# Hybrid block: gated linear recurrence, windowed attention, squared-ReLU MLP, RMS norms

A Trainium2 kernel in Tile, and a series of changes to it. Each change is traced through the code, then its result is given.

The kernel splits every large matmul operand into a rounded F32R part `hi` and a residual `lo`, and sums three partial products. The first phase projects the 256 tokens, runs the recurrence and the attention with pools `hpool` and `bpool`, and joins both branches under sigmoid gates into `mT`. The second phase opens `mpool`, `spool` and `ps_k`: `w_out` gives the residual rows `h1`, and the MLP then runs in four quarters of `FF`. In each quarter `gemm_s` computes the up projection, four of its 16 k-tiles with seven block products, four of which use `combos` of `hT`, and `gemm2` adds the down projection into `h1`. In this phase weights arrive on the sync queue into rotating `rt` slots and are split by ScalarE and VectorE into `wh` and `wl`; tracked data dependencies and the slot counts of each tag order all of it.

## The kernel

This version passes the check below.

~~~python
from contextlib import ExitStack
import concourse.bass as bass
import concourse.tile as tile
from concourse import mybir
from concourse._compat import with_exitstack
from concourse.masks import make_identity
F32 = mybir.dt.float32
F32R = mybir.dt.float32r
I32 = mybir.dt.int32
AF = mybir.ActivationFunctionType
ALU = mybir.AluOpType
AX = mybir.AxisListType
PSUM = bass.MemoryType.PSUM
P = 128
T = 256
NM = T // P
D = 2048
KD = D // P
FF = 8192
NC = 512
CH = 64
EPS = 1e-6
HG = 1024
DK = 128
NH = 4
NEG = -1e30
LN_MIN = 2.0 ** -64
C_HQ, C_HF, C_AQ, C_AK, C_GA, C_GB = 0, HG, 2 * HG, 3 * HG, 4 * HG, 4 * HG + D
C_HI, C_HG, C_AV = 0, HG, 2 * HG
def bc(ap, pos, n):
    dims = [list(d) for d in ap.ap]
    dims.insert(pos, [0, n])
    return bass.AP(tensor=ap.tensor, offset=ap.offset, ap=dims)
def rev(ap):
    (p, n), (step, size) = ap.ap
    return bass.AP(tensor=ap.tensor, offset=ap.offset + (size - 1) * step, ap=[[p, n], [-step, size]])
@with_exitstack
def tile_hybrid_block(
    ctx: ExitStack,
    tc: tile.TileContext,
    x, x_t, cols, w_in_t, w_in_n, hg_norm_w, rel_bias, w_branch_a, w_branch_b,
    w_out, w_up, w_down, norm_final_w, out,
):
    nc = tc.nc
    x, out = x[0], out[0]
    rel_bias = rel_bias[0]
    const = ctx.enter_context(tc.tile_pool(name="const", bufs=1))
    apool = ctx.enter_context(tc.tile_pool(name="apool", bufs=8))
    small = ctx.enter_context(tc.tile_pool(name="small", bufs=4))
    wpool_cm = tc.tile_pool(name="wpool", bufs=1)
    wpool = wpool_cm.__enter__()
    ps_cms = [tc.tile_pool(name=n, bufs=2, space=PSUM) for n in ("ps_acc", "ps_tp", "ps_sm")]
    ps_acc, ps_tp, ps_sm = [cm.__enter__() for cm in ps_cms]
    vt = const.tile([P, 48], F32, name="vt")
    nc.scalar.dma_start(vt, cols)
    wmix, wmlp = vt[:, 0:16], vt[:, 16:32]
    ident = const.tile([P, P], F32, name="ident")
    make_identity(nc, ident)
    ones = const.tile([P, 1], F32, name="ones")
    nc.gpsimd.memset(ones, 1.0)
    warm = const.tile([P, P], F32, name="warm")
    ps_warm = ps_sm.tile([P, P], F32, name="ps_warm", tag="sm")
    with tc.high_priority(offset=10000):
        nc.vector.memset(warm, 0.0)
        for _ in range(12):
            nc.tensor.matmul(ps_warm, warm, warm, start=True, stop=True)
    mhalf = const.tile([P, 32], F32, name="mhalf")
    nc.gpsimd.memset(mhalf[:, 0:4], -0.5)
    room = small.tile([P, 8], F32, name="room", tag="room", bufs=1)
    nc.gpsimd.memset(room, 0.0)
    def split(hi, lo, src, copy=None):
        (copy or nc.scalar.copy)(hi, src)
        nc.vector.tensor_tensor(lo, src, hi.bitcast(F32), op=ALU.subtract)
    def rsqrt(dst, ssq, n, width):
        ms = small.tile([P, width], F32, name="ms", tag=f"ms{width}")
        nc.vector.tensor_scalar(ms, ssq, 1.0 / n, EPS, op0=ALU.mult, op1=ALU.add)
        nc.gpsimd.tensor_tensor(dst, ms, mhalf[:, :width], op=ALU.pow)
    def new_act(what):
        return apool.tile([P, 4, 2, T], F32R, name=f"act_{what}", tag="act")
    def transpose4(src, what):
        tp = ps_tp.tile([P, 4, P], F32, name=f"tp_{what}", tag="tp")
        for j in range(4):
            nc.tensor.transpose(tp[:, j, :], src[:, j * P:(j + 1) * P], ident)
        return tp
    def weights(w, n0, nkt, ncols, what, pieces=None, kt0=0, beside=0):
        kpr = 4 * NC // ncols
        half = kpr // 2
        pieces = list(pieces or ())
        for k0 in range(0, nkt, kpr):
            raw = wpool.tile([P, 4 * NC], F32, name=f"raw_{what}_{k0}", tag="raw", bufs=3)
            narrow = w.shape[-1] < ncols
            if narrow:
                nb, k8 = ncols // T, (kt0 + k0) % 8
                nc.sync.dma_start(raw.rearrange("p (c a n) -> p c a n", c=nb, n=T),
                                  w[n0 // T:n0 // T + nb, (kt0 + k0) // 8, :, k8:k8 + kpr, :].rearrange("c p a n -> p c a n"))
                raw = raw.rearrange("p (c a n) -> p a c n", c=nb, n=T)
            else:
                raw = raw.rearrange("p (a n) -> p a n", n=ncols)
            def load(a, n):
                (nc.scalar if k0 + a < beside else nc.sync).dma_start(raw[:, a:a + n, :], w[n0 // ncols, (kt0 + k0) // kpr, :, a:a + n, :])
            if not pieces and not narrow:
                load(0, kpr)
            for i in range(0, kpr, half):
                wh = wpool.tile([P, 2 * NC], F32R, name=f"wh_{what}_{k0 + i}", tag="wh", bufs=4)
                wl = wpool.tile([P, 2 * NC], F32R, name=f"wl_{what}_{k0 + i}", tag="wl", bufs=4)
                wh = wh.rearrange("p (a n) -> p a n", n=ncols)
                wl = wl.rearrange("p (a n) -> p a n", n=ncols)
                a = 0
                while a < half:
                    n = pieces.pop(0) if pieces else half
                    if n < half:
                        load(i + a, n)
                    with tc.high_priority(offset=2000):
                        dst = [w_[:, a:a + n].rearrange("p a (c n) -> p a c n", n=T) if narrow else w_[:, a:a + n]
                               for w_ in (wh, wl)]
                        split(*dst, raw[:, i + a:i + a + n], nc.vector.tensor_copy if n == 1 and not beside else None)
                    for j in range(a, a + n):
                        yield k0 + i + j, wh[:, j, :], wl[:, j, :]
                    a += n
    def new_acc(what):
        return ps_acc.tile([P, 2, NC], F32, name=f"acc_{what}", tag="acc")
    def gemm(lhs, w, n0, nkt, what, tail=0, kt0=0):
        acc = [new_acc(f"{what}_{m}")[:, 0, :] for m in range(NM)] if tail else new_acc(what)
        part = (lambda m: acc[m]) if tail else (lambda m: acc[:, m, :])
        def mm(m, kt, wh, wl):
            h = lhs[kt // 4][:, kt % 4, 0, m * P:(m + 1) * P]
            lo = lhs[kt // 4][:, kt % 4, 1, m * P:(m + 1) * P]
            nc.tensor.matmul(part(m), h, wh, start=kt == 0, stop=False)
            nc.tensor.matmul(part(m), h, wl, start=False, stop=False)
            nc.tensor.matmul(part(m), lo, wh, start=False, stop=kt == nkt - 1)
        held = []
        for kt, wh, wl in weights(w, n0, nkt, NC, what, kt0=kt0):
            if kt >= nkt - tail:
                held.append((kt, wh, wl))
                continue
            for m in range(NM):
                mm(m, kt, wh, wl)
        for m in range(NM):
            for a in held:
                mm(m, *a)
        return acc
    def gemm_t(rhs, w, n0, nkt, what):
        acc = new_acc(what)
        for a in weights(w, n0, nkt, T, what):
            mm_t(acc, rhs, nkt, *a)
        return acc
    def mm_t(acc, rhs, nkt, kt, wh, wl):
        r = rhs[kt // 4][:, kt % 4]
        for cb in range(2):
            c = slice(cb * P, (cb + 1) * P)
            if kt:
                nc.tensor.matmul(acc[:, cb, 0:T], wl[:, c], r[:, 0, :], start=False, stop=False)
            nc.tensor.matmul(acc[:, cb, :], wh[:, c], r.rearrange("p u t -> p (u t)"),
                             start=kt == 0, stop=kt == nkt - 1)
            if kt == 0:
                nc.tensor.matmul(acc[:, cb, 0:T], wl[:, c], r[:, 0, :], start=False, stop=False)
    def add_parts(dst, acc):
        with tc.high_priority(offset=2000):
            nc.scalar.copy(dst, acc[:, :, T:])
            nc.vector.tensor_tensor(dst, acc[:, :, 0:T], dst, op=ALU.add)
    hpool_cm = tc.tile_pool(name="hpool", bufs=1, reuse_waits="tile")
    hp = hpool_cm.__enter__()
    def h2(what, bufs=10):
        return hp.tile([P, 2, T], F32, name=what, tag="h2", bufs=bufs)
    xT = [new_act(f"x{c}") for c in range(4)]
    accs = [new_acc("hf0"), new_acc("hq0")]
    ws = [weights(w_in_t, C_HF, KD, T, "hf0", (1, 1) + (2,) * 7),
          weights(w_in_t, C_HQ, KD, T, "hq0", (1, 1) + (2,) * 7, beside=4)]
    steps = [1, 1] + [2] * (KD // 2 - 1)
    starts = [sum(steps[:i]) for i in range(len(steps))]
    xsq = small.tile([P, NM], F32, name="xsq", tag="xsq", bufs=1)
    def squares(m):
        xr = apool.tile([P, D], F32, name=f"xr{m}", tag="act")
        nc.sync.dma_start(xr, x[m * P:(m + 1) * P, :])
        nc.scalar.activation(xr, xr, AF.Square, accum_out=xsq[:, m:m + 1])
    done = [0, 0]
    for kt, n in zip(starts, steps):
        c, a = kt // 4, kt % 4
        xw = h2(f"xw{kt}")[:, :n]
        nc.sync.dma_start(xw, x_t[:, kt:kt + n, :])
        with tc.high_priority(offset=2000):
            for j in range(n):
                g, hi = wmix[:, kt + j:kt + j + 1], xT[c][:, a + j, 0, :]
                if kt < 2:
                    nc.vector.tensor_scalar(hi, xw[:, j, :], g, None, op0=ALU.mult)
                else:
                    nc.scalar.activation(hi, xw[:, j, :], AF.Copy, scale=g)
                nc.vector.scalar_tensor_tensor(xT[c][:, a + j, 1, :], xw[:, j, :], g, hi.bitcast(F32),
                                               op0=ALU.mult, op1=ALU.subtract)
        for i in range(2):
            while done[i] < kt + n:
                mm_t(accs[i], xT, KD, *next(ws[i]))
                done[i] += 1
    def rows(factors, what):
        wide = small.tile([P, NM, P], F32, name=f"wide_{what}", tag="wide", bufs=2)
        nc.vector.tensor_copy(wide, bc(factors, 2, P))
        tp = ps_tp.tile([P, NM, P], F32, name=f"tp_{what}", tag="tp")
        for m in range(NM):
            nc.tensor.transpose(tp[:, m, :], wide[:, m, :], ident)
        r = const.tile([P, T], F32, name=f"rows_{what}")
        nc.vector.tensor_copy(r, tp.rearrange("p m t -> p (m t)"))
        return r
    l0, l1 = vt[:, 32:40], vt[:, 40:48]
    lb = const.tile([P, 8], F32, name="lb")
    omlb = const.tile([P, 8], F32, name="omlb")
    lm = const.tile([P, 8], F32, name="lm")
    e01 = const.tile([P, 2, 8], F32, name="e01")
    nc.vector.tensor_tensor(lm, l0, l1, op=ALU.max)
    nc.vector.tensor_tensor(e01[:, 0, :], l0, lm, op=ALU.subtract)
    nc.vector.tensor_tensor(e01[:, 1, :], l1, lm, op=ALU.subtract)
    nc.scalar.activation(e01, e01, AF.Exp)
    nc.vector.tensor_tensor(lm, e01[:, 0, :], e01[:, 1, :], op=ALU.add)
    nc.vector.reciprocal(lm, lm)
    nc.vector.tensor_tensor(lb, e01[:, 0, :], lm, op=ALU.mult)
    nc.vector.tensor_scalar(omlb, lb, -1.0, 1.0, op0=ALU.mult, op1=ALU.add)
    def band(v, pattern, top):
        nc.gpsimd.memset(v, 1.0)
        nc.gpsimd.affine_select(v, v, pattern=pattern, compare_op=ALU.is_ge,
                                fill=0.0, base=0, channel_multiplier=1)
        nc.gpsimd.affine_select(v, v, pattern=[[-k, n] for k, n in pattern], compare_op=ALU.is_ge,
                                fill=0.0, base=top - 1, channel_multiplier=-1)
    LEVELS = (2, 8, 32)
    mask1 = const.tile([P, 64], F32, name="mask1")
    band(mask1, [[-2, 64]], 1)
    masks = const.tile([P, len(LEVELS), 192], F32, name="masks")
    for i, B in enumerate(LEVELS):
        v = masks[:, i, :].rearrange("p (n k b) -> p n k b", k=6, b=B)
        for k0, k1 in ((0, 3), (3, 5), (5, 6)):
            band(v[:, :, k0:k1, :], [[-4 * B, 32 // B], [-B, k1 - k0], [0, B]], B)
    reset = const.tile([P, 2 * T], F32, name="reset")
    nc.gpsimd.memset(reset, 1.0)
    nc.gpsimd.memset(reset.rearrange("p (c t) -> p c t", t=CH)[:, :, 0:1], 0.0)
    hgw = const.tile([P, DK], F32, name="hgw")
    nc.gpsimd.dma_start(hgw, bass.AP(tensor=hg_norm_w.tensor, offset=hg_norm_w.offset, ap=[[0, P], [1, DK]]))
    c128 = const.tile([P, 2, 4], F32, name="c128")
    nc.gpsimd.memset(c128, 1.0)
    f0, z0 = h2("f0"), h2("zq0")
    add_parts(f0, accs[0])
    add_parts(z0, accs[1])
    acc_f1 = gemm_t(xT, w_in_t, C_HF + T, KD, "hf1")
    for m in range(NM):
        squares(m)
    rstd = const.tile([P, NM], F32, name="rstd")
    rsqrt(rstd, xsq, D, NM)
    rstd_t = rows(rstd, "rstd")
    rstd8_t = const.tile([P, T], F32, name="rstd8_t")
    nc.vector.tensor_scalar(rstd8_t, rstd_t, 0.125, None, op0=ALU.mult)
    f1, z1 = h2("f1"), h2("zq1")
    add_parts(f1, acc_f1)
    add_parts(z1, gemm_t(xT, w_in_t, C_HQ + T, KD, "hq1"))
    def z_t(col, what, dst, factor, acc=None):
        add_parts(dst, acc or gemm_t(xT, w_in_t, col, KD, what))
        nc.vector.tensor_tensor(dst, dst, bc(factor, 1, 2), op=ALU.mult)
        return dst
    def hf_pair(u, f):
        nc.vector.tensor_tensor(f, f, bc(rstd_t, 1, 2), op=ALU.mult)
        nc.scalar.activation(f, f, AF.Sigmoid)
        for h in range(2):
            hh = 2 * u + h
            nc.vector.tensor_scalar(f[:, h, :], f[:, h, :], omlb[:, hh:hh + 1], lb[:, hh:hh + 1],
                                    op0=ALU.mult, op1=ALU.add)
        kk = h2(f"kk{u}")
        nc.vector.tensor_scalar(kk, f, -1.0, 1.0, op0=ALU.mult, op1=ALU.add)
        nc.vector.tensor_scalar(f, f, LN_MIN, None, op0=ALU.max)
        lg = h2(f"lg{u}")
        nc.scalar.activation(lg, f, AF.Ln)
        b = h2(f"b{u}")
        nc.vector.tensor_tensor_scan(b.rearrange("p h t -> p (h t)"), reset,
                                     lg.rearrange("p h t -> p (h t)"), 0.0, ALU.mult, ALU.add)
        return f, kk, b
    def hq_pair(u, z, g):
        nc.vector.tensor_tensor(z, z, bc(rstd_t, 1, 2), op=ALU.mult)
        s = h2(f"sq{u}")
        nc.scalar.activation(s, z, AF.Sigmoid)
        q = hp.tile([P, 2, NM, 192], F32, name=f"q{u}", tag="q", bufs=2)
        half = lambda a: a.rearrange("p h (m t) -> p h m t", t=P)
        nc.vector.scalar_tensor_tensor(q[:, :, :, 0:P], half(z), DK ** -0.5, half(s), op0=ALU.mult, op1=ALU.mult)
        odd = lambda a: a.rearrange("p h m (j u) -> p h m j u", u=2)[:, :, :, :, 1]
        for h in range(2):
            nc.vector.tensor_tensor(q[:, h, :, P:], odd(q[:, :, :, 0:P])[:, h], odd(half(g))[:, h], op=ALU.mult)
        return q
    def v_chunk(g):
        acc = gemm(xT, w_in_n, C_HI + g * NC, KD, f"hi{g}")
        vs = []
        for m in range(NM):
            v = hp.tile([P, NC], F32, name=f"v{g}{m}", tag="tok", bufs=5)
            nc.scalar.activation(v, acc[:, m, :], AF.Copy, scale=rstd[:, m:m + 1])
            vs.append(v)
        return vs
    def hg_chunk(g):
        acc = gemm(xT, w_in_n, C_HG + g * NC, KD, f"hg{g}")
        gws = []
        for m in range(NM):
            s = hp.tile([P, NC], F32, name=f"gw{g}{m}", tag="tok", bufs=5)
            nc.scalar.activation(s, acc[:, m, :], AF.Sigmoid, scale=rstd[:, m:m + 1])
            nc.vector.scalar_tensor_tensor(s, acc[:, m, :], rstd[:, m:m + 1], s, op0=ALU.mult, op1=ALU.mult)
            s3 = s.rearrange("p (h d) -> p h d", d=DK)
            nc.vector.tensor_tensor(s3, s3, bc(hgw, 1, NH), op=ALU.mult)
            gws.append(s)
        return gws
    def hgrn_scores(n, kk, b, q):
        sd = hp.tile([P, 2, NM, P], F32, name=f"sd{n}", tag="sd", bufs=2)
        for h in range(2):
            ps = ps_sm.tile([P, NM, 192], F32, name=f"ps{n}_1{h}", tag="sm")
            for m in range(NM):
                nc.tensor.matmul(ps[:, m, :], kk[:, h, m * P:(m + 1) * P], q[:, h, m, :], start=True, stop=True)
            nc.vector.tensor_tensor(sd[:, h], ps[:, :, 0:P], bc(ident, 1, NM), op=ALU.mult)
            nc.vector.copy_predicated(sd[:, h].rearrange("p m (j u) -> p m j u", u=2)[:, :, :, 1],
                                      bc(mask1.bitcast(I32), 1, NM), ps[:, :, P:])
        for i, B in enumerate(LEVELS):
            npar = 2 * T // (4 * B)
            blocks = lambda a: a.rearrange("p h t -> p (h t)").rearrange("p (n v b) -> p n v b", v=4, b=B)
            bv = blocks(b)
            end = bv[:, :, :, B - 1]
            el = hp.tile([P, npar, 4, B], F32, name=f"el{n}_{B}", tag="e", bufs=2)
            nc.vector.tensor_tensor(el, bc(end, 3, B), bv, op=ALU.subtract)
            nc.scalar.activation(el, el, AF.Exp)
            kl = hp.tile([P, npar, 4, B], F32, name=f"kl{n}_{B}", tag="kl", bufs=3)
            nc.vector.tensor_tensor(kl, blocks(kk), el, op=ALU.mult)
            er = hp.tile([P, npar, 4, B], F32, name=f"er{n}_{B}", tag="e", bufs=2)
            rr = small.tile([P, npar, 4], F32, name=f"rr{n}_{B}", tag=f"rr{B}", bufs=2)
            if B < CH // 2:
                nc.vector.tensor_tensor(er[:, :, 1:4, :], bv[:, :, 1:4, :], bc(end[:, :, 0:3], 3, B), op=ALU.subtract)
                nc.scalar.activation(er[:, :, 1:4, :], er[:, :, 1:4, :], AF.Exp)
                nc.vector.tensor_tensor(rr[:, :, 1:3], end[:, :, 1:3], end[:, :, 0:2], op=ALU.subtract)
                nc.scalar.activation(rr[:, :, 1:3], rr[:, :, 1:3], AF.Exp)
            else:
                two = lambda a, j: a.rearrange("p n (w j) b -> p n w j b", j=2)[:, :, :, j, :]
                nc.vector.tensor_tensor(two(er, 1), two(bv, 1), bc(two(bv, 0)[:, :, :, B - 1], 3, B), op=ALU.subtract)
                nc.scalar.activation(two(er, 1), two(er, 1), AF.Exp)
                nc.scalar.activation(two(er, 0), two(bv, 0), AF.Exp)
                nc.vector.tensor_copy(rr, er[:, :, :, B - 1])
            qr = hp.tile([P, npar, 6, B], F32, name=f"qr{n}_{B}", tag="qr", bufs=2)
            wide = lambda a, k: a.rearrange("p (a n) k b -> p a n (k b)", n=32 // B)[:, :, :, k]
            qv = q[:, :, :, 0:P].rearrange("p h m t -> p (h m) t").rearrange("p a (n w) -> p a n w", w=4 * B)
            nc.vector.tensor_tensor(wide(qr, slice(0, 3 * B)), qv[:, :, :, B:], wide(er, slice(B, 4 * B)), op=ALU.mult)
            nc.vector.tensor_tensor(qr[:, :, 3:5, :], qr[:, :, 1:3, :], bc(rr[:, :, 1:3], 3, B), op=ALU.mult)
            nc.vector.tensor_tensor(qr[:, :, 5, :], qr[:, :, 4, :], bc(rr[:, :, 1], 2, B), op=ALU.mult)
            klf = kl.rearrange("p n v b -> p (n v b)")
            qrf = qr.rearrange("p n k b -> p (n k b)")
            for h in range(2):
                ps = ps_sm.tile([P, NM, 192], F32, name=f"ps{n}_{B}{h}", tag="sm")
                for m in range(NM):
                    a = 2 * h + m
                    nc.tensor.matmul(ps[:, m, :], klf[:, a * P:(a + 1) * P], qrf[:, a * 192:(a + 1) * 192],
                                     start=True, stop=True)
                dst = sd[:, h].rearrange("p m (n w) -> p m n w", w=4 * B)
                src = ps.rearrange("p m (n w) -> p m n w", w=6 * B)
                mask = masks[:, i, :].rearrange("p (n w) -> p n w", w=6 * B).bitcast(I32)
                for d0, k0, k1 in ((1, 0, 3), (2, 3, 5), (3, 5, 6)):
                    k = slice(k0 * B, k1 * B)
                    nc.vector.copy_predicated(dst[:, :, :, d0 * B:], bc(mask[:, :, k], 1, NM), src[:, :, :, k])
        heads = lambda a: a.rearrange("p (h m) v b -> p h m v b", m=NM)
        r = rr.rearrange("p (h m) v -> p h m v", m=NM)
        r0, r1 = r[:, :, 0, :], r[:, :, 1, :]
        d128 = small.tile([P, 2, 4], F32, name=f"d128{n}", tag="d128", bufs=2)
        nc.vector.tensor_copy(c128[:, :, 2], r0[:, :, 3])
        nc.vector.tensor_tensor(c128[:, :, 1], r0[:, :, 2], r0[:, :, 3], op=ALU.mult)
        nc.vector.tensor_tensor(c128[:, :, 0], c128[:, :, 1], r0[:, :, 1], op=ALU.mult)
        nc.vector.tensor_copy(d128[:, :, 1], r1[:, :, 0])
        nc.vector.tensor_tensor(d128[:, :, 2], r1[:, :, 0], r1[:, :, 1], op=ALU.mult)
        nc.vector.tensor_tensor(d128[:, :, 3], d128[:, :, 2], r1[:, :, 2], op=ALU.mult)
        kc = hp.tile([P, 2, 4, 32], F32, name=f"kc{n}", tag="kc", bufs=1)
        nc.vector.tensor_tensor(kc, heads(kl)[:, :, 0], bc(c128, 3, 32), op=ALU.mult)
        ql = hp.tile([P, 2, 4, 32], F32, name=f"ql{n}", tag="ql", bufs=1)
        nc.vector.tensor_tensor(ql[:, :, 0, :], q[:, :, 1, 0:32], heads(er)[:, :, 1, 0, :], op=ALU.mult)
        nc.vector.tensor_tensor(ql[:, :, 1:4, :], heads(qr)[:, :, 1, 0:3, :], bc(d128[:, :, 1:4], 3, 32), op=ALU.mult)
        ps = ps_sm.tile([P, 2, P], F32, name=f"ps{n}_128", tag="sm")
        for h in range(2):
            nc.tensor.matmul(ps[:, h, :], kc[:, h].rearrange("p v b -> p (v b)"),
                             ql[:, h].rearrange("p v b -> p (v b)"), start=True, stop=True)
        so = hp.tile([P, 2, P], F32, name=f"so{n}", tag="so", bufs=2)
        nc.scalar.copy(so, ps)
        return sd, so
    ya = []
    def hgrn_out(g, h0, sc, vs, gws):
        sd, so = sc
        n = f"{g}{h0}"
        hi, lo = ya[g][:, :, 0, :], ya[g][:, :, 1, :]
        os = []
        for m in range(NM):
            po = ps_sm.tile([P, 2, DK], F32, name=f"po{n}{m}", tag="sm")
            for h in range(2):
                c = slice((h0 + h) * DK, (h0 + h + 1) * DK)
                if m:
                    nc.tensor.matmul(po[:, h, :], so[:, h, :], vs[0][:, c], start=True, stop=False)
                nc.tensor.matmul(po[:, h, :], sd[:, h, m, :], vs[m][:, c], start=m == 0, stop=True)
            o = hp.tile([P, 2, DK], F32, name=f"o{n}{m}", tag="o", bufs=4)
            sq = hp.tile([P, 2, DK], F32, name=f"osq{n}{m}", tag="osq", bufs=1)
            s2 = small.tile([P, 2], F32, name=f"os{n}{m}", tag="os")
            nc.scalar.activation(sq, po, AF.Square)
            nc.vector.tensor_reduce(s2, sq, axis=AX.X, op=ALU.add)
            ro = small.tile([P, 2], F32, name=f"ro{n}{m}", tag="ro")
            rsqrt(ro, s2, DK, 2)
            for h in range(2):
                c = slice((h0 + h) * DK, (h0 + h + 1) * DK)
                nc.vector.scalar_tensor_tensor(o[:, h, :], po[:, h, :], ro[:, h:h + 1], gws[m][:, c],
                                               op0=ALU.mult, op1=ALU.mult)
            os.append(o)
        def finish():
            for m in range(NM):
                tp = ps_tp.tile([P, 2, P], F32, name=f"tpo{n}{m}", tag="tp")
                for h in range(2):
                    nc.tensor.transpose(tp[:, h, :], os[m][:, h, :], ident)
                split(hi[:, h0:h0 + 2, m * P:(m + 1) * P], lo[:, h0:h0 + 2, m * P:(m + 1) * P], tp)
        return finish
    def fq(u):
        if u == 0:
            f, z = f0, z0
        elif u == 1:
            f, z = f1, z1
        else:
            f, z = h2(f"f{u}"), h2(f"zq{u}")
            add_parts(f, gemm_t(xT, w_in_t, C_HF + u * T, KD, f"hf{u}"))
            add_parts(z, gemm_t(xT, w_in_t, C_HQ + u * T, KD, f"hq{u}"))
        g, kk, b = hf_pair(u, f)
        return kk, b, hq_pair(u, z, g)
    out0 = out1 = None
    for g in range(2):
        ya.append(new_act(f"ya{g}"))
        u = 2 * g
        a0 = fq(u)
        if out1:
            out1()
        a1 = fq(u + 1)
        vs = v_chunk(g)
        s0 = hgrn_scores(u, *a0)
        gws = hg_chunk(g)
        s1 = hgrn_scores(u + 1, *a1)
        out0 = hgrn_out(g, 0, s0, vs, gws)
        def out1(g=g, s1=s1, vs=vs, gws=gws, out0=out0):
            finish = hgrn_out(g, 2, s1, vs, gws)
            out0()
            finish()
    acc_q0 = gemm_t(xT, w_in_t, C_AQ, KD, "aq00")
    out1()
    hpool_cm.__exit__(None, None, None)
    bpool_cm = tc.tile_pool(name="bpool", bufs=1, reuse_waits="tile")
    bp = bpool_cm.__enter__()
    yb = []
    def qk_chunk(col, what, factor, acc=None):
        return z_t(col, what, bp.tile([P, 2, T], F32, name=f"{what}T", tag="qk", bufs=6), factor, acc)
    def attn_head(g, j, pr, qT, kT):
        hd = g * 8 + 2 * pr + j
        r = slice(64 * j, 64 * j + 64)
        bias = bp.tile([P, T], F32, name=f"bias{hd}", tag="bias", bufs=3)
        rb = rel_bias[hd]
        nc.gpsimd.dma_start(bias, bass.AP(tensor=rb.tensor, offset=rb.offset + P + 1, ap=[[1, P], [1, T]]))
        nc.gpsimd.memset(bias[0:CH, 0:CH], NEG)
        ps = ps_sm.tile([P, 3 * P], F32, name=f"s{hd}", tag="sm")
        nc.tensor.matmul(ps[:, 0:P], qT[r, 0:P], kT[r, 0:P], start=True, stop=True)
        nc.tensor.matmul(ps[:, P:], qT[r, P:T], kT[r, :], start=True, stop=True)
        s = bp.tile([P, 3 * P], F32, name=f"sb{hd}", tag="s", bufs=2)
        nc.vector.tensor_tensor(s[:, 0:P], ps[:, 0:P], rev(bias[:, 0:P]), op=ALU.add)
        nc.vector.tensor_tensor(s[:, P:], ps[:, P:], rev(bias), op=ALU.add)
        mx = small.tile([P, 2], F32, name=f"mx{hd}", tag="mx")
        nc.vector.tensor_reduce(mx[:, 0:1], s[:, 0:P], axis=AX.X, op=ALU.max, negate=True)
        nc.vector.tensor_reduce(mx[:, 1:2], s[:, P:], axis=AX.X, op=ALU.max, negate=True)
        sums = small.tile([P, 2], F32, name=f"sum{hd}", tag="sums")
        nc.scalar.activation(s[:, 0:P], s[:, 0:P], AF.Exp, bias=mx[:, 0:1], accum_out=sums[:, 0:1])
        nc.scalar.activation(s[:, P:], s[:, P:], AF.Exp, bias=mx[:, 1:2], accum_out=sums[:, 1:2])
        rs = small.tile([P, 2], F32, name=f"rs{hd}", tag="rs")
        nc.vector.reciprocal(rs, sums)
        tp = ps_tp.tile([P, 3, P], F32, name=f"tpp{hd}", tag="tp")
        for i in range(3):
            nc.tensor.transpose(tp[:, i, :], s[:, i * P:(i + 1) * P], ident)
        pt = bp.tile([P, 3, P], F32, name=f"pt{hd}", tag="pt", bufs=4)
        nc.scalar.copy(pt, tp)
        return pt, rs
    def attn_values(g, pr, hds, vs):
        hi, lo = yb[g][:, :, 0, :], yb[g][:, :, 1, :]
        po = ps_sm.tile([P, NM, 2, 64], F32, name=f"pa{g}{pr}", tag="sm")
        for j, (pt, rs) in enumerate(hds):
            c = slice(P * pr + 64 * j, P * pr + 64 * j + 64)
            nc.tensor.matmul(po[:, 0, j, :], pt[:, 0, :], vs[0][:, c], start=True, stop=True)
            nc.tensor.matmul(po[:, 1, j, :], pt[:, 1, :], vs[0][:, c], start=True, stop=False)
            nc.tensor.matmul(po[:, 1, j, :], pt[:, 2, :], vs[1][:, c], start=False, stop=True)
        o = bp.tile([P, NM, 2, 64], F32, name=f"oa{g}{pr}", tag="oa", bufs=2)
        for j, (pt, rs) in enumerate(hds):
            for m in range(NM):
                nc.vector.tensor_scalar(o[:, m, j, :], po[:, m, j, :], rs[:, m:m + 1], None, op0=ALU.mult)
        def finish():
            tp = ps_tp.tile([P, NM, P], F32, name=f"tpa{g}{pr}", tag="tp")
            for m in range(NM):
                nc.tensor.transpose(tp[:, m, :], o[:, m].rearrange("p j d -> p (j d)"), ident)
            split(hi[:, pr, :], lo[:, pr, :], tp.rearrange("p m t -> p (m t)"))
        return finish
    def gate_chunk(col, what):
        acc = gemm(xT, w_in_t, col, KD, what)
        gate = []
        for m in range(NM):
            s = bp.tile([P, NC], F32, name=f"gate_{what}{m}", tag="gate", bufs=16)
            nc.scalar.activation(s, acc[:, m, :], AF.Sigmoid, scale=rstd[:, m:m + 1])
            gate.append(s)
        return gate
    for g in range(2):
        qT = [qk_chunk(C_AQ + g * NC + i * T, f"aq{g}{i}", rstd8_t, None if g or i else acc_q0) for i in range(2)]
        kT = [qk_chunk(C_AK + g * NC + i * T, f"ak{g}{i}", rstd_t) for i in range(2)]
        acc = gemm(xT, w_in_n, C_AV + g * NC, KD, f"av{g}")
        vs = []
        for m in range(NM):
            v = bp.tile([P, NC], F32, name=f"av{g}{m}", tag="av", bufs=4)
            nc.scalar.activation(v, acc[:, m, :], AF.Copy, scale=rstd[:, m:m + 1])
            vs.append(v)
        yb.append(new_act(f"yb{g}"))
        hds, fin = None, None
        for pr in range(5):
            last, lastfin = hds, fin
            if pr < 4:
                hds = [attn_head(g, j, pr, qT[pr // 2][:, pr % 2, :], kT[pr // 2][:, pr % 2, :]) for j in range(2)]
            if last:
                fin = attn_values(g, pr - 1, last, vs)
            if lastfin:
                lastfin()
        fin()
    ga = [gate_chunk(C_GA + n * NC, f"ga{n}") for n in range(4)]
    gb = [gate_chunk(C_GB + n * NC, f"gb{n}") for n in range(4)]
    mT = []
    def turn(n):
        mT.append(new_act(f"m{n}"))
        hi, lo = mT[n][:, :, 0, :], mT[n][:, :, 1, :]
        for m in range(NM):
            tp = transpose4(ga[n][m], f"m{n}{m}")
            split(hi[:, :, m * P:(m + 1) * P], lo[:, :, m * P:(m + 1) * P], tp)
    for n in range(4):
        for y, w, gate, what in ((ya, w_branch_a, ga[n], "ba"), (yb, w_branch_b, gb[n], "bb")):
            acc = gemm(y, w, n * NC, 8, f"{what}{n}")
            for m in range(NM):
                nc.vector.tensor_tensor(gate[m], acc[:, m, :], gate[m], op=ALU.mult)
            if what == "ba" and n:
                turn(n - 1)
        for m in range(NM):
            nc.vector.tensor_tensor(ga[n][m], ga[n][m], gb[n][m], op=ALU.add)
    turn(3)
    bpool_cm.__exit__(None, None, None)
    wpool_cm.__exit__(None, None, None)
    for cm in ps_cms[::-1]:
        cm.__exit__(None, None, None)
    mp = ctx.enter_context(tc.tile_pool(name="mpool", bufs=1, reuse_waits="tile"))
    RT, WB, TB = 8, 6, 9
    sp = ctx.enter_context(tc.tile_pool(name="spool", bufs=1, reuse_waits="tile"))
    ps_k = ctx.enter_context(tc.tile_pool(name="ps_k", bufs=7, space=PSUM, reuse_waits="tile"))
    ps_tp = ctx.enter_context(tc.tile_pool(name="ps_tp2", bufs=1, space=PSUM, reuse_waits="tile"))
    def piece(w, n0, kt, q, what):
        raw = sp.tile([P, 2 * NC], F32, name=f"raw_{what}", tag="rt", bufs=RT)
        if w.shape[-1] < NC:
            nb = NC // T
            src = w[n0 // T:n0 // T + nb, kt // 8, :, kt % 8:kt % 8 + q, :].rearrange("c p a n -> p c a n")
            nc.sync.dma_start(raw[:, :q * NC].rearrange("p (c a n) -> p c a n", c=nb, n=T), src)
        else:
            nc.sync.dma_start(raw[:, :q * NC].rearrange("p (a n) -> p a n", n=NC), w[n0 // NC, kt // 4, :, kt % 4:kt % 4 + q, :])
        return raw[:, :q * NC]
    def parts(raw, w, q, what):
        made = [sp.tile([P, 2 * NC], F32R, name=f"{n}_{what}", tag=n, bufs=WB)[:, :q * NC] for n in ("wh", "wl")]
        dst, src = made, raw
        if w.shape[-1] < NC:
            dst = [t.rearrange("p (a c n) -> p a c n", a=q, n=T) for t in made]
            src = raw.rearrange("p (c a n) -> p a c n", a=q, n=T)
        with tc.high_priority(offset=2000):
            split(dst[0], dst[1], src)
        return [t.rearrange("p (a n) -> p a n", a=q) for t in made]
    def bank(what):
        return ps_k.tile([P, NC], F32, name=f"acc_{what}", tag="k")
    def mm3(acc, hi, lo, wh, wl, first, last):
        nc.tensor.matmul(acc, hi, wh, start=first, stop=False)
        nc.tensor.matmul(acc, hi, wl, start=False, stop=False)
        nc.tensor.matmul(acc, lo, wh, start=False, stop=last)
    def lhs_of(lhs, kt, m):
        return [lhs[kt // 4][:, kt % 4, u, m * P:(m + 1) * P] for u in range(2)]
    def gemm2(lhs, w, n0, what, kt0=0, tail=0):
        acc = [bank(f"{what}{m}") for m in range(NM)]
        held = []
        def mm(m, k, wh, wl):
            for a in range(2):
                mm3(acc[m], *lhs_of(lhs, k + a, m), wh[:, a], wl[:, a], k + a == 0, k + a == KD - 1)
        for k in range(0, KD, 2):
            ps = (k, *parts(piece(w, n0, kt0 + k, 2, f"{what}{k}"), w, 2, f"{what}{k}"))
            if k >= KD - tail:
                held.append(ps)
                continue
            for m in range(NM):
                mm(m, *ps)
        for m in range(NM):
            for ps in held:
                mm(m, *ps)
        return acc
    def combos(lhs, n, what):
        full = []
        for j in range(2):
            f = mp.tile([P, n, T], F32, name=f"full_{what}{j}", tag="full", bufs=2)
            nc.vector.tensor_tensor(f, lhs[j][:, :n, 0, :].bitcast(F32), lhs[j][:, :n, 1, :].bitcast(F32), op=ALU.add)
            full.append(f)
        a11, a21 = full[0][:, :, :P], full[0][:, :, P:]
        a12, a22 = full[1][:, :, :P], full[1][:, :, P:]
        made = {}
        s = {i: mp.tile([P, n, P], F32, name=f"s{i}_{what}", tag="tmp", bufs=TB) for i in (5, 2, 4, 7)}
        nc.vector.tensor_tensor(s[5], a22, a21, op=ALU.subtract)
        nc.vector.scalar_tensor_tensor(s[2], s[5], -1.0, a11, op0=ALU.mult, op1=ALU.subtract)
        nc.vector.tensor_tensor(s[4], a12, s[2], op=ALU.add)
        nc.vector.tensor_tensor(s[7], a11, a21, op=ALU.subtract)
        for i in (5, 7, 2, 4):
            t = mp.tile([P, n, 2, P], F32R, name=f"S{i}_{what}", tag=f"S{i}", bufs=1)
            split(t[:, :, 0, :], t[:, :, 1, :], s[i])
            made[i] = t
        return made
    def gemm_s(lhs, S, w, n0, groups, what, kt0=0, between=None):
        n1 = n0 + NC
        b = {i: bank(f"{what}p{i}") for i in ("1", "5", "7", "6", "11", "12", "21")}
        j = 0
        nS = sum(groups)
        for q in groups:
            B = {}
            for i, (n, k) in {"22": (n1, 4 + j), "12": (n1, j), "11": (n0, j), "21": (n0, 4 + j)}.items():
                B[i] = piece(w, n, kt0 + k, q, f"{what}{i}_{j}")
            def add(dst, a, c):
                with tc.high_priority(offset=2000):
                    nc.vector.tensor_tensor(B[dst], B[a], B[c], op=ALU.add)
            def product(i, lh, src, n):
                wh, wl = parts(B[src], w, q, f"{what}{n}_{j}")
                for a in range(q):
                    mm3(b[i], *lh(j + a), wh[:, a], wl[:, a], j + a == 0, i in "1567" and j + a == nS - 1)
            def of(m, jj):
                return lambda k: lhs_of(lhs, k + 4 * jj, m)
            def comb(i):
                return lambda k: [S[i][:, k, u, :] for u in range(2)]
            product("1", of(0, 0), "11", "p1")
            product("12", comb(4), "22", "p3")
            add("22", "12", "22")
            add("12", "11", "12")
            product("5", comb(5), "12", "p5")
            product("7", comb(7), "22", "p7")
            add("11", "22", "11")
            product("6", comb(2), "11", "p6")
            product("11", of(0, 1), "21", "p2")
            add("21", "11", "21")
            product("21", of(1, 1), "21", "p4")
            j += q
        tmp = lambda n: mp.tile([P, NC], F32, name=f"{n}_{what}", tag="tmp", bufs=TB)
        s1, X, W, Y, Z = (tmp(n) for n in ("s1", "sx", "sw", "sy", "sz"))
        nc.scalar.copy(s1, b["1"])
        nc.vector.tensor_tensor(X, b["6"], s1, op=ALU.add)
        nc.vector.tensor_tensor(W, b["5"], X, op=ALU.add)
        nc.vector.tensor_tensor(Y, b["7"], X, op=ALU.add)
        nc.vector.tensor_tensor(Z, b["7"], W, op=ALU.add)
        if between:
            between()
        b["22"] = bank(f"{what}p8")
        rest = []
        for k, stop in ((nS, 4), (4 + nS, KD)):
            while k < stop:
                q = 1 if k % 2 else 2
                rest.append((k, q))
                k += q
        for k, q in rest:
            end = k + q == KD
            for n in range(2):
                wh, wl = parts(piece(w, n0 + n * NC, kt0 + k, q, f"{what}r{n}_{k}"), w, q, f"{what}r{n}_{k}")
                for m in range(NM):
                    i = "12"[m] + "12"[n]
                    for a in range(q):
                        mm3(b[i], *lhs_of(lhs, k + a, m), wh[:, a], wl[:, a], i == "22" and (k, a) == (nS, 0), end and a == q - 1)
        return [(0, 0, b["11"], s1, ALU.add), (1, 0, b["21"], Y, ALU.add), (0, 1, b["12"], W, ALU.subtract), (1, 1, b["22"], Z, ALU.subtract)]
    groups = (2,)
    h1 = [[None] * NM for _ in range(4)]
    ssq2 = small.tile([P, NM, 4], F32, name="ssq2", tag="ssq2")
    hT = []
    for n in range(4):
        for m in range(NM):
            t = mp.tile([P, NC], F32, name=f"h1_{n}_{m}", tag="h1", bufs=8)
            nc.scalar.dma_start(t, x[m * P:(m + 1) * P, n * NC:(n + 1) * NC])
            h1[n][m] = t
        acc = gemm2(mT, w_out, n * NC, f"wo{n}")
        hT.append(new_act(f"h{n}"))
        hi, lo = hT[n][:, :, 0, :], hT[n][:, :, 1, :]
        for m in range(NM):
            t = h1[n][m]
            nc.vector.tensor_tensor(t, acc[m], t, op=ALU.add)
            tp = transpose4(t, f"h{n}{m}")
            tmp = mp.tile([P, 4, P], F32, name=f"hw_{n}_{m}", tag="tmp", bufs=TB)
            nc.vector.tensor_tensor(tmp, tp, bc(wmlp[:, 4 * n:4 * n + 4], 2, P), op=ALU.mult)
            split(hi[:, :, m * P:(m + 1) * P], lo[:, :, m * P:(m + 1) * P], tmp)
            junk = mp.tile([P, NC], F32, name=f"hsq_{n}_{m}", tag="tmp", bufs=TB)
            nc.scalar.activation(junk, t, AF.Square, accum_out=ssq2[:, m, n:n + 1])
        if n == 1:
            S = combos(hT, sum(groups), "h")
    ssum2 = small.tile([P, NM], F32, name="ssum2", tag="ssum")
    nc.vector.tensor_reduce(ssum2, ssq2, axis=AX.X, op=ALU.add)
    rstd2 = const.tile([P, NM], F32, name="rstd2")
    rsqrt(rstd2, ssum2, D, NM)
    ssq3 = small.tile([P, NM, 4], F32, name="ssq3", tag="ssq3")
    ssum3 = small.tile([P, NM], F32, name="ssum3", tag="ssum")
    rstd3 = const.tile([P, NM], F32, name="rstd3")
    NQ = 4
    for qd in range(NQ):
        last = qd == NQ - 1
        uT = []
        pend = []
        def turn():
            c, rs = pend.pop(0)
            uT.append(new_act(f"u{qd}{c}"))
            hi, lo = uT[-1][:, :, 0, :], uT[-1][:, :, 1, :]
            for m in range(NM):
                tp = transpose4(rs[m], f"u{qd}{c}{m}")
                split(hi[:, :, m * P:(m + 1) * P], lo[:, :, m * P:(m + 1) * P], tp)
        for c in range(0, 4, 2):
            rs = {}
            for m, n, acc, t, op in gemm_s(hT, S, w_up, qd * (FF // NQ) + c * NC, groups, f"up{qd}{c}",
                                           between=lambda: [turn() for _ in list(pend)]):
                with tc.high_priority(offset=2000):
                    nc.vector.tensor_tensor(t, acc, t, op=op)
                nc.scalar.activation(t, t, AF.Relu, scale=rstd2[:, m:m + 1])
                nc.scalar.activation(t, t, AF.Square)
                rs[m, n] = t
            for n in range(2):
                pend.append((c + n, [rs[m, n] for m in range(NM)]))
        while pend:
            turn()
        if last:
            wf = apool.tile([P, D], F32, name="wf", tag="act")
            nc.scalar.dma_start(wf, bass.AP(tensor=norm_final_w.tensor, offset=norm_final_w.offset, ap=[[0, P], [1, D]]))
        for n in range(4):
            end = last and n == 3
            acc = gemm2(uT, w_down, n * NC, f"dn{qd}{n}", kt0=qd * KD, tail=8 if end else 0)
            for m in range(NM):
                t = h1[n][m]
                nc.vector.tensor_tensor(t, acc[m], t, op=ALU.add)
                if not last:
                    continue
                junk = mp.tile([P, NC], F32, name=f"ysq_{n}_{m}", tag="tmp", bufs=TB)
                nc.scalar.activation(junk, t, AF.Square, accum_out=ssq3[:, m, n:n + 1])
                if not end:
                    nc.vector.tensor_tensor(t, t, wf[:, n * NC:(n + 1) * NC], op=ALU.mult)
                    continue
                nc.vector.tensor_reduce(ssum3[:, m:m + 1], ssq3[:, m, :], axis=AX.X, op=ALU.add)
                rsqrt(rstd3[:, m:m + 1], ssum3[:, m:m + 1], D, 1)
                f = rstd3[:, m:m + 1]
                for i in range(4):
                    t = h1[i][m]
                    if i == 3:
                        nc.vector.scalar_tensor_tensor(t, t, f, wf[:, i * NC:(i + 1) * NC], op0=ALU.mult, op1=ALU.mult)
                    elif i == 2:
                        nc.vector.tensor_scalar(t, t, f, None, op0=ALU.mult)
                    else:
                        nc.scalar.activation(t, t, AF.Copy, scale=f)
                    (nc.sync if i % 2 else nc.scalar).dma_start(out[m * P:(m + 1) * P, i * NC:(i + 1) * NC], t)
_INS = ["x", "x_t", "cols", "w_in_t", "w_in_n", "hg_norm_w", "rel_bias", "w_branch_a", "w_branch_b", "w_out",
        "w_up", "w_down", "norm_final_w"]
_OUTS = [((1, 256, 2048), "float32")]
def kernel(**inputs):
    import numpy as _np
    import concourse.bacc as _bacc
    import concourse.tile as _tile
    from concourse import mybir as _mybir
    from concourse.bass_utils import run_bass_kernel_spmd as _run
    nc = _bacc.Bacc("TRN2", target_bir_lowering=False, num_devices=1)
    arrays, args = {}, []
    inputs = {n: _np.asarray(a) for n, a in inputs.items()}
    inputs["x_t"] = inputs["x"][0].T.reshape(16, 128, 256).transpose(1, 0, 2)
    inputs["cols"] = _np.concatenate([inputs[n].reshape(16, 128).T for n in ("norm_mix_w", "norm_mlp_w", "lb_logits")], 1)
    def tiles(w, ncols):
        k, n = w.shape
        kpr = 4 * NC // ncols
        return w.reshape(k // (P * kpr), kpr, P, n // ncols, ncols).transpose(3, 0, 2, 1, 4)
    w = inputs["w_in"][0]
    inputs["w_in_t"] = tiles(_np.concatenate([w[:, 0:2 * HG], w[:, 4 * HG:6 * HG], w[:, 7 * HG:]], 1), T)
    inputs["w_in_n"] = tiles(_np.concatenate([w[:, 2 * HG:4 * HG], w[:, 6 * HG:7 * HG]], 1), NC)
    for name, ncols in (("w_branch_a", T), ("w_branch_b", T), ("w_out", NC), ("w_up", T), ("w_down", NC)):
        inputs[name] = tiles(inputs[name][0], ncols)
    for name in _INS:
        a = _np.ascontiguousarray(inputs[name])
        arrays[f"in_{name}_dram"] = a
        args.append(nc.dram_tensor(f"in_{name}_dram", a.shape, _mybir.dt.from_np(a.dtype), kind="ExternalInput").ap())
    for i, (shape, dtype) in enumerate(_OUTS):
        dt = _mybir.dt.from_np(_np.dtype(dtype))
        args.append(nc.dram_tensor(f"out_{i}_dram", shape, dt, kind="ExternalOutput").ap())
    with _tile.TileContext(nc) as tc:
        tile_hybrid_block(tc, *args)
    r = _run(nc, [arrays], core_ids=[0])
    got = tuple(r.results[0][f"out_{i}_dram"] for i in range(len(_OUTS)))
    return got[0]
~~~

## The check

Each version is built for the chip and then run in the instruction-level simulator with its race detector on. The run must end, and the outputs must be finite and agree with the reference within bounds. A version can fail by a data race (a PSUM bank conflict among them), a semaphore race, a deadlock, NaN or inf, wrong values, a read of memory that it has not written, or a refusal by the build. The simulator fills memory that was never written with NaN and refuses most reads of bytes that still belong to an earlier tile. Tile gives a tile its slot at its first write; tiles of one tag take their slots in the order in which the code first writes them, while other ready work may be reordered; a deadlock over slots is found when the kernel is built.

## Change 1, to the kernel above

~~~diff
--- before.py
+++ after.py
@@ -537,7 +537,7 @@
     for cm in ps_cms[::-1]:
         cm.__exit__(None, None, None)
     mp = ctx.enter_context(tc.tile_pool(name="mpool", bufs=1, reuse_waits="tile"))
-    RT, WB, TB = 8, 6, 9
+    RT, WB, TB = 7, 6, 9
     sp = ctx.enter_context(tc.tile_pool(name="spool", bufs=1, reuse_waits="tile"))
     ps_k = ctx.enter_context(tc.tile_pool(name="ps_k", bufs=7, space=PSUM, reuse_waits="tile"))
     ps_tp = ctx.enter_context(tc.tile_pool(name="ps_tp2", bufs=1, space=PSUM, reuse_waits="tile"))
@@ -599,11 +599,11 @@
         nc.vector.tensor_tensor(s[4], a12, s[2], op=ALU.add)
         nc.vector.tensor_tensor(s[7], a11, a21, op=ALU.subtract)
         for i in (5, 7, 2, 4):
-            t = mp.tile([P, n, 2, P], F32R, name=f"S{i}_{what}", tag=f"S{i}", bufs=1)
+            t = mp.tile([P, n, 2, P], F32R, name=f"S{i}_{what}", tag=f"S{i}{what[0]}", bufs=1)
             split(t[:, :, 0, :], t[:, :, 1, :], s[i])
             made[i] = t
         return made
-    def gemm_s(lhs, S, w, n0, groups, what, kt0=0, between=None):
+    def gemm_s(lhs, S, w, n0, groups, what, kt0=0, between=None, fold=None):
         n1 = n0 + NC
         b = {i: bank(f"{what}p{i}") for i in ("1", "5", "7", "6", "11", "12", "21")}
         j = 0
@@ -642,6 +642,9 @@
         nc.vector.tensor_tensor(W, b["5"], X, op=ALU.add)
         nc.vector.tensor_tensor(Y, b["7"], X, op=ALU.add)
         nc.vector.tensor_tensor(Z, b["7"], W, op=ALU.add)
+        if fold:
+            for m, n, t, op in ((0, 0, s1, ALU.add), (1, 0, Y, ALU.add), (0, 1, W, ALU.subtract), (1, 1, Z, ALU.subtract)):
+                nc.vector.tensor_tensor(t, t, fold(m, n), op=op)
         if between:
             between()
         b["22"] = bank(f"{what}p8")
@@ -660,7 +663,7 @@
                     for a in range(q):
                         mm3(b[i], *lhs_of(lhs, k + a, m), wh[:, a], wl[:, a], i == "22" and (k, a) == (nS, 0), end and a == q - 1)
         return [(0, 0, b["11"], s1, ALU.add), (1, 0, b["21"], Y, ALU.add), (0, 1, b["12"], W, ALU.subtract), (1, 1, b["22"], Z, ALU.subtract)]
-    groups = (2,)
+    groups, dgroups = (2,), (2,)
     h1 = [[None] * NM for _ in range(4)]
     ssq2 = small.tile([P, NM, 4], F32, name="ssq2", tag="ssq2")
     hT = []
@@ -687,6 +690,17 @@
     nc.vector.tensor_reduce(ssum2, ssq2, axis=AX.X, op=ALU.add)
     rstd2 = const.tile([P, NM], F32, name="rstd2")
     rsqrt(rstd2, ssum2, D, NM)
+    def down(uT, Su, qd, last):
+        for n0 in (0, 2):
+            if last and n0:
+                for n in (2, 3):
+                    acc = gemm2(uT, w_down, n * NC, f"dn{qd}{n}", kt0=qd * KD, tail=8 if n == 3 else 0)
+                    for m in range(NM):
+                        yield n, m, acc[m], None, None
+                continue
+            for m, n, acc, t, op in gemm_s(uT, Su, w_down, n0 * NC, dgroups, f"dn{qd}{n0}", kt0=qd * KD,
+                                           fold=lambda m, n: h1[n0 + n][m]):
+                yield n0 + n, m, acc, t, op
     ssq3 = small.tile([P, NM, 4], F32, name="ssq3", tag="ssq3")
     ssum3 = small.tile([P, NM], F32, name="ssum3", tag="ssum")
     rstd3 = const.tile([P, NM], F32, name="rstd3")
@@ -702,10 +716,16 @@
             for m in range(NM):
                 tp = transpose4(rs[m], f"u{qd}{c}{m}")
                 split(hi[:, :, m * P:(m + 1) * P], lo[:, :, m * P:(m + 1) * P], tp)
+        Su = {}
+        def turns():
+            while pend:
+                turn()
+            if len(uT) == 2:
+                Su.update(combos(uT, sum(dgroups), f"u{qd}"))
         for c in range(0, 4, 2):
             rs = {}
             for m, n, acc, t, op in gemm_s(hT, S, w_up, qd * (FF // NQ) + c * NC, groups, f"up{qd}{c}",
-                                           between=lambda: [turn() for _ in list(pend)]):
+                                           between=turns):
                 with tc.high_priority(offset=2000):
                     nc.vector.tensor_tensor(t, acc, t, op=op)
                 nc.scalar.activation(t, t, AF.Relu, scale=rstd2[:, m:m + 1])
@@ -713,17 +733,18 @@
                 rs[m, n] = t
             for n in range(2):
                 pend.append((c + n, [rs[m, n] for m in range(NM)]))
-        while pend:
-            turn()
+        turns()
         if last:
             wf = apool.tile([P, D], F32, name="wf", tag="act")
             nc.scalar.dma_start(wf, bass.AP(tensor=norm_final_w.tensor, offset=norm_final_w.offset, ap=[[0, P], [1, D]]))
-        for n in range(4):
-            end = last and n == 3
-            acc = gemm2(uT, w_down, n * NC, f"dn{qd}{n}", kt0=qd * KD, tail=8 if end else 0)
-            for m in range(NM):
-                t = h1[n][m]
-                nc.vector.tensor_tensor(t, acc[m], t, op=ALU.add)
+        for n, m, acc, t, op in down(uT, Su, qd, last):
+                end = last and n == 3
+                r = h1[n][m]
+                if t is not None:
+                    nc.vector.tensor_tensor(r, acc, t, op=op)
+                else:
+                    nc.vector.tensor_tensor(r, acc, r, op=ALU.add)
+                t = r
                 if not last:
                     continue
                 junk = mp.tile([P, NC], F32, name=f"ysq_{n}_{m}", tag="tmp", bufs=TB)
~~~

The down projection, but for the last two column blocks of the last quarter, now goes through `gemm_s`, with `combos` of `uT` taken inside `turns`, `h1` folded in by `fold`, separate S tags for `hT` and `uT`, and `RT` at 7. Two things are to be checked: whether the added S tags fit in SBUF beside `full`, `tmp` and the `spool` buffers, and whether `Su` is complete, from the right `uT` tiles, before `down` reads it.

`const` holds 8.625 KiB per partition with each tile padded to 32 bytes (`masks` 2,304 bytes, `reset` 2,048, two row tiles of 1,024), the tags of `small` hold 6 KiB, and `apool` holds eight `act` tiles of 8 KiB. These 78.625 KiB stay open beside `mpool`. In `mpool`, `tmp` takes 9 × 2 = 18 KiB, `h1` 8 × 2 = 16 and `full` 2 × 2 = 4. The tag `f"S{i}{what[0]}"` now names eight buffers of 2 KiB, four for `hT` and four for `uT`, so 16 KiB, and `mpool` comes to 54.

`spool` asks for (7 + 6 + 6) × 4 = 76 KiB. The sum is 208.625 KiB, while the Trainium skill's page "SBUF — State Buffer" leaves about 208 KiB usable. `spool` opens after `mpool` and finds about 75.4 KiB.

`turns` meets `len(uT)` at 0, then 2, then 4, so `Su` is filled once, from `uT[0]` and `uT[1]`, before `down`. That place holds, but the allocation of `spool` stops the build.

Verdict: the build refuses it.

Result: the version was refused by the build.

~~~text
ValueError: Not enough space for pool "spool" with 76 kb per partition, max_allocated=0 in MemoryType.SB. There was 75.21875 kb per partition left
  Pool allocated at kernel.py:541
  line 798, in kernel: tile_hybrid_block(tc, *args)
~~~

## Change 2, to the kernel above

~~~diff
--- before.py
+++ after.py
@@ -537,7 +537,7 @@
     for cm in ps_cms[::-1]:
         cm.__exit__(None, None, None)
     mp = ctx.enter_context(tc.tile_pool(name="mpool", bufs=1, reuse_waits="tile"))
-    RT, WB, TB = 8, 6, 9
+    RT, WB, TB = 7, 6, 9
     sp = ctx.enter_context(tc.tile_pool(name="spool", bufs=1, reuse_waits="tile"))
     ps_k = ctx.enter_context(tc.tile_pool(name="ps_k", bufs=7, space=PSUM, reuse_waits="tile"))
     ps_tp = ctx.enter_context(tc.tile_pool(name="ps_tp2", bufs=1, space=PSUM, reuse_waits="tile"))
@@ -587,7 +587,7 @@
     def combos(lhs, n, what):
         full = []
         for j in range(2):
-            f = mp.tile([P, n, T], F32, name=f"full_{what}{j}", tag="full", bufs=2)
+            f = mp.tile([P, n, T], F32, name=f"full_{what}{j}", tag="tmp", bufs=TB)
             nc.vector.tensor_tensor(f, lhs[j][:, :n, 0, :].bitcast(F32), lhs[j][:, :n, 1, :].bitcast(F32), op=ALU.add)
             full.append(f)
         a11, a21 = full[0][:, :, :P], full[0][:, :, P:]
@@ -599,11 +599,11 @@
         nc.vector.tensor_tensor(s[4], a12, s[2], op=ALU.add)
         nc.vector.tensor_tensor(s[7], a11, a21, op=ALU.subtract)
         for i in (5, 7, 2, 4):
-            t = mp.tile([P, n, 2, P], F32R, name=f"S{i}_{what}", tag=f"S{i}", bufs=1)
+            t = mp.tile([P, n, 2, P], F32R, name=f"S{i}_{what}", tag=f"S{i}{what[0]}", bufs=1)
             split(t[:, :, 0, :], t[:, :, 1, :], s[i])
             made[i] = t
         return made
-    def gemm_s(lhs, S, w, n0, groups, what, kt0=0, between=None):
+    def gemm_s(lhs, S, w, n0, groups, what, kt0=0, between=None, fold=None):
         n1 = n0 + NC
         b = {i: bank(f"{what}p{i}") for i in ("1", "5", "7", "6", "11", "12", "21")}
         j = 0
@@ -642,6 +642,9 @@
         nc.vector.tensor_tensor(W, b["5"], X, op=ALU.add)
         nc.vector.tensor_tensor(Y, b["7"], X, op=ALU.add)
         nc.vector.tensor_tensor(Z, b["7"], W, op=ALU.add)
+        if fold:
+            for m, n, t, op in ((0, 0, s1, ALU.add), (1, 0, Y, ALU.add), (0, 1, W, ALU.subtract), (1, 1, Z, ALU.subtract)):
+                nc.vector.tensor_tensor(t, t, fold(m, n), op=op)
         if between:
             between()
         b["22"] = bank(f"{what}p8")
@@ -660,7 +663,7 @@
                     for a in range(q):
                         mm3(b[i], *lhs_of(lhs, k + a, m), wh[:, a], wl[:, a], i == "22" and (k, a) == (nS, 0), end and a == q - 1)
         return [(0, 0, b["11"], s1, ALU.add), (1, 0, b["21"], Y, ALU.add), (0, 1, b["12"], W, ALU.subtract), (1, 1, b["22"], Z, ALU.subtract)]
-    groups = (2,)
+    groups, dgroups = (2,), (2,)
     h1 = [[None] * NM for _ in range(4)]
     ssq2 = small.tile([P, NM, 4], F32, name="ssq2", tag="ssq2")
     hT = []
@@ -687,6 +690,17 @@
     nc.vector.tensor_reduce(ssum2, ssq2, axis=AX.X, op=ALU.add)
     rstd2 = const.tile([P, NM], F32, name="rstd2")
     rsqrt(rstd2, ssum2, D, NM)
+    def down(uT, Su, qd, last):
+        for n0 in (0, 2):
+            if last and n0:
+                for n in (2, 3):
+                    acc = gemm2(uT, w_down, n * NC, f"dn{qd}{n}", kt0=qd * KD, tail=8 if n == 3 else 0)
+                    for m in range(NM):
+                        yield n, m, acc[m], None, None
+                continue
+            for m, n, acc, t, op in gemm_s(uT, Su, w_down, n0 * NC, dgroups, f"dn{qd}{n0}", kt0=qd * KD,
+                                           fold=lambda m, n: h1[n0 + n][m]):
+                yield n0 + n, m, acc, t, op
     ssq3 = small.tile([P, NM, 4], F32, name="ssq3", tag="ssq3")
     ssum3 = small.tile([P, NM], F32, name="ssum3", tag="ssum")
     rstd3 = const.tile([P, NM], F32, name="rstd3")
@@ -702,10 +716,16 @@
             for m in range(NM):
                 tp = transpose4(rs[m], f"u{qd}{c}{m}")
                 split(hi[:, :, m * P:(m + 1) * P], lo[:, :, m * P:(m + 1) * P], tp)
+        Su = {}
+        def turns():
+            while pend:
+                turn()
+            if len(uT) == 2:
+                Su.update(combos(uT, sum(dgroups), f"u{qd}"))
         for c in range(0, 4, 2):
             rs = {}
             for m, n, acc, t, op in gemm_s(hT, S, w_up, qd * (FF // NQ) + c * NC, groups, f"up{qd}{c}",
-                                           between=lambda: [turn() for _ in list(pend)]):
+                                           between=turns):
                 with tc.high_priority(offset=2000):
                     nc.vector.tensor_tensor(t, acc, t, op=op)
                 nc.scalar.activation(t, t, AF.Relu, scale=rstd2[:, m:m + 1])
@@ -718,12 +738,15 @@
         if last:
             wf = apool.tile([P, D], F32, name="wf", tag="act")
             nc.scalar.dma_start(wf, bass.AP(tensor=norm_final_w.tensor, offset=norm_final_w.offset, ap=[[0, P], [1, D]]))
-        for n in range(4):
-            end = last and n == 3
-            acc = gemm2(uT, w_down, n * NC, f"dn{qd}{n}", kt0=qd * KD, tail=8 if end else 0)
-            for m in range(NM):
-                t = h1[n][m]
-                nc.vector.tensor_tensor(t, acc[m], t, op=ALU.add)
+        Su = combos(uT, sum(dgroups), f"u{qd}")
+        for n, m, acc, t, op in down(uT, Su, qd, last):
+                end = last and n == 3
+                r = h1[n][m]
+                if t is not None:
+                    nc.vector.tensor_tensor(r, acc, t, op=op)
+                else:
+                    nc.vector.tensor_tensor(r, acc, r, op=ALU.add)
+                t = r
                 if not last:
                     continue
                 junk = mp.tile([P, NC], F32, name=f"ysq_{n}_{m}", tag="tmp", bufs=TB)
~~~

The down projection, but for the last two column blocks of the last quarter, moves to `gemm_s` with `h1` folded in, `full` shares the `tmp` tag, `RT` drops to 7, and `combos` of `uT` runs in `turns` and again before `down`. Two things are to be checked: whether nine `tmp` slots suffice for `combos` beside the tiles `gemm_s` still holds, and whether the second `combos` can reuse the single-buffer S slots of the first.

In the `c = 2` call of `gemm_s`, the four tiles in `rs` from `c = 0` plus `s1`, `X`, `W`, `Y`, `Z` fill nine `tmp` slots. `turns` then transposes the four, their last read, and `X` ends with the adds for `W` and `Y`. Four stay held. `combos` writes both `full` tiles, `s[5]`, `s[2]` and `s[4]`, which makes nine. Its sixth tile, `s[7]`, reads only `full[0]`; `full[1]` is read by `s[5]` and `s[4]` alone, both earlier, so its slot passes to `s[7]`. Before the second `combos`, `while pend` has transposed the last four, so six of nine suffice.

The first S tiles of `uT` are touched only by their own `split`, because `Su` is rebound before `down`. Their slots are free for the second set. That set is read by `down`, which precedes the next quarter's `combos`, and `hT` has tags of its own.

The pools need 78.625 + 50 + 76 = 204.625 KiB of 208. The fold also holds: `acc - (W - h1)` is `acc - W + h1`.

Verdict: it passes the check.

Result: the version passed the check.

## Change 3, on top of change 2

~~~diff
--- before.py
+++ after.py
@@ -537,7 +537,7 @@
     for cm in ps_cms[::-1]:
         cm.__exit__(None, None, None)
     mp = ctx.enter_context(tc.tile_pool(name="mpool", bufs=1, reuse_waits="tile"))
-    RT, WB, TB = 7, 6, 9
+    RT, WB, TB = 8, 6, 9
     sp = ctx.enter_context(tc.tile_pool(name="spool", bufs=1, reuse_waits="tile"))
     ps_k = ctx.enter_context(tc.tile_pool(name="ps_k", bufs=7, space=PSUM, reuse_waits="tile"))
     ps_tp = ctx.enter_context(tc.tile_pool(name="ps_tp2", bufs=1, space=PSUM, reuse_waits="tile"))
@@ -587,7 +587,7 @@
     def combos(lhs, n, what):
         full = []
         for j in range(2):
-            f = mp.tile([P, n, T], F32, name=f"full_{what}{j}", tag="tmp", bufs=TB)
+            f = mp.tile([P, n, T], F32, name=f"full_{what}{j}", tag="full", bufs=2)
             nc.vector.tensor_tensor(f, lhs[j][:, :n, 0, :].bitcast(F32), lhs[j][:, :n, 1, :].bitcast(F32), op=ALU.add)
             full.append(f)
         a11, a21 = full[0][:, :, :P], full[0][:, :, P:]
@@ -599,7 +599,7 @@
         nc.vector.tensor_tensor(s[4], a12, s[2], op=ALU.add)
         nc.vector.tensor_tensor(s[7], a11, a21, op=ALU.subtract)
         for i in (5, 7, 2, 4):
-            t = mp.tile([P, n, 2, P], F32R, name=f"S{i}_{what}", tag=f"S{i}{what[0]}", bufs=1)
+            t = mp.tile([P, n, 2, P], F32R, name=f"S{i}_{what}", tag=f"S{i}", bufs=1)
             split(t[:, :, 0, :], t[:, :, 1, :], s[i])
             made[i] = t
         return made
@@ -716,16 +716,10 @@
             for m in range(NM):
                 tp = transpose4(rs[m], f"u{qd}{c}{m}")
                 split(hi[:, :, m * P:(m + 1) * P], lo[:, :, m * P:(m + 1) * P], tp)
-        Su = {}
-        def turns():
-            while pend:
-                turn()
-            if len(uT) == 2:
-                Su.update(combos(uT, sum(dgroups), f"u{qd}"))
         for c in range(0, 4, 2):
             rs = {}
             for m, n, acc, t, op in gemm_s(hT, S, w_up, qd * (FF // NQ) + c * NC, groups, f"up{qd}{c}",
-                                           between=turns):
+                                           between=lambda: [turn() for _ in list(pend)]):
                 with tc.high_priority(offset=2000):
                     nc.vector.tensor_tensor(t, acc, t, op=op)
                 nc.scalar.activation(t, t, AF.Relu, scale=rstd2[:, m:m + 1])
~~~

This change restores `RT` to 8 and `full` to its own tag, gives all `combos` results the same S tags, and drops `turns`, leaving one `combos` of `uT` per quarter. Two things are to be checked: whether the pools fit in SBUF with these sizes, and whether every read of the S tiles made from `hT` comes before `combos` of `uT` first writes those single-buffer tags.

`mpool` needs 4 KiB for `full`, 18 for `tmp`, 8 for four S tags and 16 for `h1`, 46 in all. `spool` needs (8 + 6 + 6) × 4 = 80 KiB. With 78.625 KiB in `const`, `small` and `apool` the sum is 204.625, under the 208 usable per the Trainium skill's page "SBUF — State Buffer". The sizes fit.

`S` from `hT` fills the tags S5, S7, S2 and S4, each with `bufs=1`, and `gemm_s(hT, S, w_up, ...)` reads it in all four quarters. `Su = combos(uT, ...)` of quarter 0 stands before the reads of quarters 1 to 3 and needs the same slots.

The first `gemm_s` of `down` makes seven `wh` tiles for its block products, and of these only product p1 can run and release its tile. p3, p5, p7 and p6 wait for `Su`; p2 and p4 wait because banks "11" and "21" are first written after bank "12", which p3 opens. All `WB` = 6 slots stay held. Quarter 1's up products need later `wh` tiles, so they never read `S`, `S` is never released, and `Su` is never written.

Verdict: it deadlocks.

Result: the version deadlocked.

~~~text
DeadlockException: Deadlock detected!
Tile S5_u0_6959 (needed by I-6960, InstTensorCopy from kernel.py::72) is waiting for a slot of tag 'S5' of pool 'mpool' (bufs=1); all of that tag's slots are held by S5_h_5860.
Tile S2_u0_6965 (needed by I-6966, InstTensorCopy from kernel.py::72) is waiting for a slot of tag 'S2' of pool 'mpool' (bufs=1); all of that tag's slots are held by S2_h_5866.
Tile S7_u0_6962 (needed by I-6963, InstTensorCopy from kernel.py::72) is waiting for a slot of tag 'S7' of pool 'mpool' (bufs=1); all of that tag's slots are held by S7_h_5863.
Tile S4_u0_6968 (needed by I-6969, InstTensorCopy from kernel.py::72) is waiting for a slot of tag 'S4' of pool 'mpool' (bufs=1); all of that tag's slots are held by S4_h_5869.
[cut]
~~~

## Change 4, on top of change 2

~~~diff
--- before.py
+++ after.py
@@ -733,12 +733,10 @@
                 rs[m, n] = t
             for n in range(2):
                 pend.append((c + n, [rs[m, n] for m in range(NM)]))
-        while pend:
-            turn()
+        turns()
         if last:
             wf = apool.tile([P, D], F32, name="wf", tag="act")
             nc.scalar.dma_start(wf, bass.AP(tensor=norm_final_w.tensor, offset=norm_final_w.offset, ap=[[0, P], [1, D]]))
-        Su = combos(uT, sum(dgroups), f"u{qd}")
         for n, m, acc, t, op in down(uT, Su, qd, last):
                 end = last and n == 3
                 r = h1[n][m]
~~~

The quarter's closing loop over `pend` becomes a call to `turns`, and the `combos` call before `down` goes, so `down` uses the `Su` that `turns` fills. Two things are to be checked: whether `turns` meets `len(uT) == 2` exactly once per quarter and fills `Su` before `down` reads it, and whether the S slots of one quarter are free when the next writes them.

Each quarter starts with `uT = []` and `Su = {}`, and `turns` is called three times. At `between` of `c = 0`, `pend` is empty and `len(uT)` is 0. At `between` of `c = 2`, two entries are turned, `len(uT)` is 2, and `combos` reads `uT[0]` and `uT[1]`, whose splits are already traced. The closing call turns two more, `len(uT)` is 4, and `combos` is skipped. `Su` is thus filled once, before `down` receives it.

The tags S5u, S7u, S2u and S4u have one slot each. Their readers are the products p3, p5, p6 and p7 in the `gemm_s` calls of `down`. The next write comes in the next quarter's `c = 2` call, after all of these in the code, and those products need `wh` tiles and banks that stand earlier in their tags than any of the next quarter. The slots come free without help from later work.

`tmp` also holds during `combos`: `s1`, `W`, `Y`, `Z`, two `full` tiles, `s[5]`, `s[2]` and `s[4]` make nine, and `s[7]` takes the slot of `full[1]`, last read by `s[4]`.

Verdict: it passes the check.

Result: the version passed the check.

## Change 5, to the kernel above

~~~diff
--- before.py
+++ after.py
@@ -97,7 +97,7 @@
             else:
                 raw = raw.rearrange("p (a n) -> p a n", n=ncols)
             def load(a, n):
-                (nc.scalar if k0 + a < beside else nc.sync).dma_start(raw[:, a:a + n, :], w[n0 // ncols, (kt0 + k0) // kpr, :, a:a + n, :])
+                nc.sync.dma_start(raw[:, a:a + n, :], w[n0 // ncols, (kt0 + k0) // kpr, :, a:a + n, :])
             if not pieces and not narrow:
                 load(0, kpr)
             for i in range(0, kpr, half):
@@ -113,7 +113,7 @@
                     with tc.high_priority(offset=2000):
                         dst = [w_[:, a:a + n].rearrange("p a (c n) -> p a c n", n=T) if narrow else w_[:, a:a + n]
                                for w_ in (wh, wl)]
-                        split(*dst, raw[:, i + a:i + a + n], nc.vector.tensor_copy if n == 1 and not beside else None)
+                        split(*dst, raw[:, i + a:i + a + n], nc.vector.tensor_copy if n == 1 else None)
                     for j in range(a, a + n):
                         yield k0 + i + j, wh[:, j, :], wl[:, j, :]
                     a += n
~~~

All weight loads in `load` now go out on `nc.sync`, and single-k-tile splits of `hq0` use `nc.vector.tensor_copy` instead of the scalar copy. Two things are to be checked: whether the interleaved `hf0` and `hq0` loads can wait for the three `raw` slots on one queue without a cycle, and whether the vector copy leaves `wh` and `wl` summing to the weights.

With `ncols` = 256, one `raw` tile covers `kpr` = 8 k-tiles, so `hf0` and `hq0` use two each. Three take the three slots: `raw_hf0_0`, `raw_hq0_0`, `raw_hf0_8`. The first load into `raw_hq0_8`, at step `kt = 8`, waits for the last split of `raw_hf0_0`, that of k-tiles 6 and 7. Their load left on the same queue at step `kt = 6`, and their `wh_hf0_4` is the third of four slots. `wh_hf0_8` waits for products of k-tiles 0 to 3, whose `xw` and weight loads are earlier still. The nine `xw` tiles fit the ten `h2` slots. Each wait points at loads already issued, so no cycle forms.

Pieces of one k-tile occur only for k-tiles 0 and 1 of `hf0` and `hq0`. `split` writes `hi` as F32R with `tensor_copy`, then `nc.vector.tensor_tensor(lo, src, hi.bitcast(F32), op=ALU.subtract)` reads the `hi` that was stored, a tracked dependency. The subtraction is FP32, so `lo` is the residual of whatever rounding the copy made, and `wh` plus `wl` gives the weight up to the rounding of `lo`.

Verdict: it passes the check.

Result: the version passed the check.
